# A change to a kernel

A Trainium2 kernel in raw Bass. Each change is traced through the code before it is run; then its result is given, and at the end why.

## The inputs

From the reference program:

~~~python
D_MODEL = 1024
BATCH = 1
SEQ = 256
DEPTH = 2
CHUNK = 64
Q_BLOCK = 128
HEAD_DIM = 64
ROPE_DIM = HEAD_DIM // 4
ROPE_THETA = 500000.0
RMS_EPS = 1e-6
A_HEADS = D_MODEL // (2 * HEAD_DIM)
A_WIDTH = A_HEADS * HEAD_DIM
B_HEADS = D_MODEL // (4 * HEAD_DIM)
B_QK_WIDTH = B_HEADS * 2 * HEAD_DIM
B_VDIM = 2 * HEAD_DIM
B_WIDTH = B_HEADS * B_VDIM
C_WIDTH = D_MODEL // 2
CONV_W = 3
D_HEADS = D_MODEL // (2 * HEAD_DIM)
D_WIDTH = D_HEADS * HEAD_DIM
D_LEFT_CHUNKS = 8
D_BAND = (D_LEFT_CHUNKS + 1) * CHUNK
REL_CLIP = 128
X_HEADS = 4
X_HEAD_DIM = D_MODEL // X_HEADS
N_MEM = 256
D_FF = 2816
N_EVEN = (DEPTH + 1) // 2
N_ODD = DEPTH // 2
EVEN_SIZES = (A_WIDTH, A_WIDTH, A_WIDTH, A_HEADS, B_QK_WIDTH, B_QK_WIDTH, B_WIDTH)
ODD_SIZES = (C_WIDTH, C_WIDTH, C_WIDTH, D_WIDTH, D_WIDTH, D_WIDTH)
EVEN_IN = 3 * A_WIDTH + A_HEADS + 2 * B_QK_WIDTH + B_WIDTH
ODD_IN = 3 * C_WIDTH + 3 * D_WIDTH
EVEN_MIX = A_WIDTH + B_WIDTH
ODD_MIX = C_WIDTH + D_WIDTH
DEPTH_2 = 1
def setup_inputs(seed=0):
    out = dict(first_inputs(seed))
    for name, value in second_inputs(seed + 1).items():
        if name != "x":
            out[name + "_2"] = value
    return out
def setup_inputs(seed=0):
    import zlib
    import numpy as np
    out = dict(_drawn_inputs(seed))
    spreads = {}
    factors = {'odd_qk_gains': 8.0,
     'x_qk_gains': 5.368,
     'norm_mix_2': 8.0,
     'sinks_2': 40.457,
     'lam_re_2': 64.0,
     'lam_im_2': 52.568,
     'log_step_2': 60.296,
     'b_re_2': 64.0,
     'b_im_2': 64.0,
     'c_re_2': 64.0,
     'c_im_2': 64.0,
     'norm_ffn_2': 3.965,
     'norm_final_2': 7.986}
    for name, (base, spread) in spreads.items():
        noise = np.random.default_rng([zlib.crc32(name.encode()), seed]).standard_normal(out[name].shape)
        drawn = base * np.exp(spread * noise) if base else spread * noise
        out[name] = jnp.asarray(drawn.astype(out[name].dtype))
    for name, factor in factors.items():
        out[name] = (out[name] * factor).astype(out[name].dtype)
    return out
~~~

## The kernel

This version passes the check below. Parts that the changes do not touch are left out, as marked.

~~~python
import math
from contextlib import ExitStack
import numpy as np
import concourse.bass as bass
from concourse import mybir
F32 = mybir.dt.float32
F32R = mybir.dt.float32r
I32 = mybir.dt.int32
ALU = mybir.AluOpType
ACT = mybir.ActivationFunctionType
AX = mybir.AxisListType.X
P = 128
# ... lines 13 to 18 left out
SLOT = 1024
NRAW = 4
NSPLIT = 3
# ... lines 22 to 32 left out
CONST_N = 904 + 128
# ... lines 34 to 57 left out
    def take(self):
        out, self.free = self.free, []
        return out
    def put(self, *toks):
        self.free += toks
# ... lines 63 to 66 left out
    def next(self):
        b = self.bufs[self.n % len(self.bufs)]
        self.n += 1
        return b
class Queue:
    def __init__(self, eng, sem):
        self.eng, self.sem, self.count, self.seen = eng, sem, 0, {}
    def wait(self, toks):
# ... lines 75 to 84 left out
    def op(self, fn, after=(), inc=True):
        self.wait(after)
        ins = fn(self.eng)
        if not inc:
            return None
        self.count += 1
        ins.then_inc(self.sem, 1)
        return (self.sem, self.count)
    def last(self):
        return (self.sem, self.count) if self.count else None
# ... lines 95 to 97 left out
def build_in(nc, D, ctx, plan):
    def sb(name, shape, dt=F32):
        return ctx.enter_context(nc.sbuf_tensor(name, shape, dt))
# ... lines 101 to 105 left out
    pool = Queue(nc.gpsimd, newsem("s_pool"))
    sp = Queue(nc.sync, newsem("s_sp"))
    dsem = {}
    def dma(q, out, in_, name, after=()):
        if name not in dsem:
            dsem[name] = [newsem("d_" + name), 0]
        d = dsem[name]
        d[1] += 16
        q.wait(after)
        q.eng.dma_start(out, in_).then_inc(d[0], 16)
        return (d[0], d[1])
    def snapshot():
        return [q.last() for q in (pe, act, dve, pool)]
    raw = [sb(f"raw{i}", [P, SLOT]) for i in range(NRAW)]
# ... lines 120 to 122 left out
    hT = [sb(f"hT{i}", [P, 8, 256], F32R) for i in range(2)]
# ... lines 124 to 126 left out
    S_rot = Rot([R1[:, 512 * i:512 * i + 512] for i in range(4)])
# ... lines 128 to 130 left out
    R2 = sb("R2", [P, 4096])
    xkT = R2[:, 0:2048].rearrange("p (k t) -> p k t", k=8)
    xv = R2[:, 2048:4096].rearrange("p (t n) -> p t n", t=2)
    vsb = sb("vsb", [P, 2, 512])
    O = sb("O", [P, 2, 1024])
    M = sb("M", [P, 2, 1024])
    cumT = M[0:8, 0, 512:1024].rearrange("p (a n) -> p a n", a=2)
    biasA = sb("biasA", [P, 8, 256])
    biasB = sb("biasB", [P, 8, 256])
    gates = [xkT.rearrange("p k t -> p (k t)").rearrange("p (t n) -> p t n", t=2), xv, O[:, :, :]]
    fs_rot = Rot([biasA[:, 2 * i:2 * i + 2, :].rearrange("p a b -> p (a b)") for i in range(4)])
    fa_rot = Rot([biasB[:, 2 * i:2 * i + 2, :].rearrange("p a b -> p (a b)") for i in range(4)])
    sqj_rot = Rot([sb(f"sqj{i}", [P, 512])[:, :] for i in range(2)])
    cst = sb("cst", [P, CONST_N])
    gcol = sb("gcol", [P, 112])
    rows = sb("rows", [112, P])
    st = sb("st", [P, 1700])
    evg = sb("evg", [P, 4, 64])
    odg = sb("odg", [P, 2, 64])
# ... lines 150 to 156 stand in the diff
    ssr = R1[0:16, 2304:2688].rearrange("p (a n) -> p a n", a=3)
    lsr = R1[0:16, 2688:2690]
    rope = sb("rope", [P, 2, 2, 8])
    rtmp_rot = Rot([sb(f"rtmp{i}", [P, 4, 8, 8])[:, :, :, :] for i in range(1)])
# ... lines 161 to 167 stand in the diff
    pq = [M[:, :, :].rearrange("p r (j n) -> p r j n", j=4), pq0[1]]
    spill = nc.dram_tensor("phases", (4, P, 2048), F32, kind="Internal").ap()
    tabs = M[:, 0, :].rearrange("p (a j n) -> p a j n", a=2, j=4)
    uT = vsb[:, :, :].rearrange("p a n -> p (a n)").rearrange("p (k t) -> p k t", k=4)
    banks = [Buf(ctx.enter_context(nc.psum_tensor(f"b{i}", [P, 512], F32))) for i in range(8)]
    gpair = [(banks[0], banks[1]), (banks[2], banks[3])]
    gcount = [0]
    tb = [banks[4], banks[5], banks[6]]
    tcount = [0]
# ... lines 177 to 183 stand in the diff
        assert stn[0] <= 1700, stn
        return st[:, stn[0] - n:stn[0]]
    ident = cst[:, 0:128]
    tri = cst[:, 128:256]
    ones = cst[:, 256:384]
    maskc = cst[:, 384:640]
    maskb = cst[:, 640:896]
    inv8 = cst[:, 896:904]
    flip = cst[:, 904:1032]
    def sel(h, n):
        return cst[0:8, h:h + 1].to_broadcast([8, n])
    def v(d):
# ... lines 196 to 202 stand in the diff
            dma(sp, rows[88:96, :], v("norm_ffn_2").rearrange("l (k p) -> (l k) p", p=P), "rows"),
            dma(sp, rows[96:108, :], v("odd_conv_w").rearrange("o w (k p) -> (o w k) p", p=P), "rows"),
            dma(sp, rows[108:112, :], v("d_skip_2").rearrange("l (k p) -> (l k) p", p=P), "rows")][-1]
    tsm = [dma(pool, evg[:, :, :].rearrange("p a b -> p (a b)"), bc_rows(v("even_qk_gains"), 256), "sm"),
# ... lines 207 to 213 stand in the diff
           dma(pool, ssr[:, 1, :], v("lam_im_2").rearrange("l (j a) p -> (l j) (a p)", a=2), "sm"),
           dma(pool, lsr[:, :], v("log_step_2").rearrange("l (j a) -> (l j) a", a=2), "sm")][-1]
    tz = pool.op(lambda e: e.memset(BL[:, :, :, :], 0.0))
    for ri, nm in enumerate(("b_re_2", "b_im_2")):
        src = v(nm).rearrange("l (j a) p h -> a p (l j) h", a=2)
        for a in range(2):
            tbl = dma(pool, BL[64 * a:64 * a + 64, ri, :, 16 * a:16 * a + 16], src[a], "bl", [tz])
# ... lines 221 to 225 left out
    def advance(upto):
        if plan is None:
            return
        while stage["split"] < min(upto + 1, len(plan)):
            j = stage["split"]
            while stage["loaded"] < min(j + NRAW, len(plan)):
                i = stage["loaded"]
                stage["loaded"] += 1
                name, l, k0, nk, pieces = plan[i]
# ... lines 235 to 252 left out
    def piece(name, l, k0, nk, pieces):
        j = stage["used"]
        stage["used"] += 1
        entry = (name, l, k0, nk, tuple(pieces))
        order.append(entry)
        if plan is not None:
            assert plan[j] == entry, (plan[j], entry)
        advance(j + NSPLIT - 1)
        n = nk * sum(w for _, w in pieces)
        hi, lo = (a[j % NSPLIT][:, 0:n].rearrange("p (k n) -> p k n", k=nk) for a in (whi, wlo))
        return hi, lo, splittok.get(j, []), j
    def release(j, tok):
        spfree[j % NSPLIT] = tok
    def per_piece(width):
        return SLOT // width
    def products(bank_ap, a, b, start, stop, after, inc, skip=False):
        (ah, al), (bh, bl) = a, b
        pe.op(lambda e: e.matmul(bank_ap, ah, bh, start=start, stop=False, skip_group_check=skip), after, inc=False)
        pe.op(lambda e: e.matmul(bank_ap, ah, bl, start=False, stop=False, skip_group_check=skip), inc=False)
        return pe.op(lambda e: e.matmul(bank_ap, al, bh, start=False, stop=stop, skip_group_check=skip), inc=inc)
# ... lines 273 to 278 stand in the diff
                return got
# ... lines 280 to 286 stand in the diff
            hi, lo, tok, j = piece(W[0], W[1], k0, nk, pieces)
            if k0 and middle:
                middle()
                middle = None
            for kk in range(nk):
                kt = k0 + kk
# ... lines 293 to 299 stand in the diff
            release(j, r)
# ... lines 301 to 307 stand in the diff
            nk = min(per_piece(width), KT - k0)
            hi, lo, tok, j = piece(W[0], W[1], k0, nk, pieces)
            for kk in range(nk):
                kt = k0 + kk
# ... lines 312 to 318 stand in the diff
                        done[m // 2] = r
            release(j, r)
        return pair, done
    def rsqrt(src, n, after):
        y, t = stat(n), stat(n)
        yi, ti = y.bitcast(I32), t.bitcast(I32)
        r = dve.op(lambda e: e.tensor_scalar(ti, src.bitcast(I32), 1, None, ALU.logical_shift_right), after)
        r = dve.op(lambda e: e.tensor_scalar(yi, ti, -1.0, 1597463007.0, ALU.mult, ALU.add), [r])
        for _ in range(3):
            r = dve.op(lambda e: e.tensor_tensor(t, y, y, ALU.mult), [r])
            r = dve.op(lambda e: e.scalar_tensor_tensor(out=t, in0=t, scalar=-0.5, in1=src, op0=ALU.mult,
                                                        op1=ALU.mult), [r])
            r = dve.op(lambda e: e.scalar_tensor_tensor(out=y, in0=t, scalar=1.5, in1=y, op0=ALU.add,
                                                        op1=ALU.mult), [r])
        return y, r
    def rstd(ss, n, count, after):
        ms = stat(n)
# ... lines 336 to 348 stand in the diff
            r = dve.op(lambda e: e.tensor_copy(hi, src), list(after) + list(free))
# ... lines 350 to 390 stand in the diff
        if pick == "act" or (pick is None and evac_n[0] % 2):
            return act.op(lambda e: e.activation(dst, src, ACT.Copy), after)
        return dve.op(lambda e: e.tensor_copy(dst, src), after)
    def add_x(bank, t, n0, scale, tok):
        r = dve.op(lambda e: e.scalar_tensor_tensor(out=x[:, t, n0:n0 + 512], in0=bank.ap[:, :], scalar=scale,
                                                    in1=x[:, t, n0:n0 + 512], op0=ALU.mult, op1=ALU.add), [tok])
        bank.put(r)
        return r
    def both(T, k0=0):
        return lambda kt, t: tuple(a[:, k0 + kt, t * P:(t + 1) * P] for a in T)
# ... lines 401 to 415 stand in the diff
        nch = F // (P * per)
        acc = banks[0:4]
        pair = (banks[4], banks[5])
        accfree = [b.take() for b in acc]
        aTfree = [oTb.take(), []]
        aTfree[1] = list(aTfree[0])
        tcnt = [0]
        made = {}
        def turn(c, toks, bufs):
            def go():
                out = []
                for g in range(per // 2):
                    b = banks[6 + tcnt[0] % 2]
                    tcnt[0] += 1
                    fb = b.take()
                    for i in range(2):
                        for t in range(2):
                            jj = 2 * g + i
# ... lines 434 to 462 left out
        fin = [None] * 4
        middle = None
        for c in range(nch):
            pcs = [(256 * c, 256), (F + 256 * c, 256)] if gated else [(512 * c, 512)]
            _, done = gemm(both(hT), 8, (names[0], l), pcs, hr, pair, middle)
            toks, bufs = [], []
            for t in range(2):
# ... lines 470 to 478 left out
                pair[t].put(r)
                s.put(r)
                toks.append(r)
                bufs.append(a)
# ... lines 483 to 496 stand in the diff
    pending = []
    late = []
    def finish_late():
        while late:
            f, into = late.pop(0)
# ... lines 502 to 519 left out
    def head_prep(bank, tok, nh, hd, gain, dst, k0, t, rope_on=False, dstfree=()):
# ... lines 521 to 523 left out
        ss = stat(nh)
# ... lines 525 to 527 left out
        r = dve.op(lambda e: e.tensor_tensor(n3, bank.ap[:, 0:w].rearrange("p (h d) -> p h d", h=nh),
                                             rs.unsqueeze(2).to_broadcast([P, nh, hd]), ALU.mult), [r])
        bank.put(r)
        r = pool.op(lambda e: e.tensor_tensor(n3, n3, gain.unsqueeze(1).to_broadcast([P, nh, hd]), ALU.mult),
                    [r, tsm])
        if rope_on:
            tmp = rtmp_rot.next()
            ft = tmp.take()
            q = tmp.ap
# ... lines 537 to 543 stand in the diff
            tmp.put(r)
        nt = w // P
        def finish():
            b = nextbank()
            fb = b.take()
            for i in range(nt):
                r2 = pe.op(lambda e, i=i: e.transpose(b.ap[:, i * P:(i + 1) * P], sq.ap[:, i * P:(i + 1) * P], ident),
                           [r, tgc] + fb, inc=(i == nt - 1))
            r3 = evac(dst[:, k0:k0 + nt, t * P:(t + 1) * P], b.ap[:, 0:nt * P].rearrange("p (k n) -> p k n", k=nt),
# ... lines 553 to 557 left out
    def softmax_group(s, nh, nk, tok, sink=None):
        s3 = s.ap[:, 0:nh * nk].rearrange("p (h k) -> p h k", h=nh)
        nm, sm = stat(nh), stat(nh)
# ... lines 561 to 578 left out
        fb = b.take()
# ... lines 580 to 662 left out
    def transpose_out(src_cols, k0, toks, oT_free):
        out = []
        for g in range(2):
# ... lines 666 to 673 left out
            hi, lo = flat(oT, k0 + 2 * g, 2)
# ... lines 675 to 679 left out
    tg = {}
    b0 = nextbank()
    r = pe.op(lambda e: e.transpose(b0.ap[:, 0:112], rows[:, :], cst[0:112, 0:112]), [tcst, trow])
    tgc = dve.op(lambda e: e.tensor_copy(gcol[:, :], b0.ap[:, 0:112]), [r])
    b0.put(tgc)
    def trig_prep():
        r = dve.op(lambda e: e.tensor_copy(posf[:, :], posr[:, :]), [tsm])
        r0 = dve.op(lambda e: e.tensor_copy(ssr[:, 2, :].rearrange("p (a n) -> p a n", a=2),
                                            lsr[:, :].unsqueeze(2).to_broadcast([16, 2, 64])), [tsm])
        b = nextbank()
        fb = b.take()
        pe.op(lambda e: e.transpose(b.ap[:, 0:2], posf[:, :], cst[0:2, 0:2]), [r, tcst] + fb, inc=False)
        for i in range(3):
            r = pe.op(lambda e, i=i: e.transpose(b.ap[:, 16 + 16 * i:32 + 16 * i], ssr[:, i, :], cst[0:16, 0:16]),
# ... lines 694 to 700 stand in the diff
        for t in range(2):
            r = dve.op(lambda e, t=t: e.tensor_scalar(ang[:, 8 * t:8 * t + 8], inv8, raw[:, t:t + 1], None, ALU.mult),
                       [r])
        r = dve.op(lambda e: e.tensor_tensor(ang[:, 16:32], li, SM[:, 0, :], ALU.mult), [r, rdt])
        k, kh, kl, pk = stat(32), stat(32), stat(32), pieces_of_two_pi()
        r = dve.op(lambda e: e.tensor_scalar(k, ang, 1.0 / TWO_PI, MAGIC, ALU.mult, ALU.add), [r])
        r = dve.op(lambda e: e.tensor_scalar(k, k, MAGIC, None, ALU.subtract), [r])
        r = dve.op(lambda e: e.tensor_scalar(kh, k, 1.0 / 2048, MAGIC, ALU.mult, ALU.add), [r])
        r = dve.op(lambda e: e.tensor_scalar(kh, kh, MAGIC, 2048.0, ALU.subtract, ALU.mult), [r])
        r = dve.op(lambda e: e.tensor_tensor(kl, k, kh, ALU.subtract), [r])
        for kk, pp in ((kh, pk[0]), (kl, pk[0]), (kh, pk[1]), (kl, pk[1]), (kh, pk[2]), (kl, pk[2]), (k, pk[3])):
# ... lines 712 to 715 left out
        na = stat(32)
        r2 = dve.op(lambda e: e.tensor_scalar(na, ang, -1.0, None, ALU.mult), [r])
        r2 = dve.op(lambda e: e.tensor_tensor(na, na, ang, ALU.min), [r2])
        r2 = dve.op(lambda e: e.tensor_scalar(na, na, math.pi / 2, None, ALU.add), [r2])
        sn, cs = stat(32), stat(32)
        r1 = act.op(lambda e: e.activation(sn, ang, ACT.Sin), [r])
        r2 = act.op(lambda e: e.activation(cs, na, ACT.Sin), [r2])
        r = dve.op(lambda e: e.tensor_copy(rope[:, 0, :, :].rearrange("p a b -> p (a b)"), cs[:, 0:16]), [r2])
        tro = dve.op(lambda e: e.tensor_copy(rope[:, 1, :, :].rearrange("p a b -> p (a b)"), sn[:, 0:16]), [r1])
# ... lines 725 to 728 left out
        rm = act.op(lambda e: e.activation(SM[:, 1, :], w[0], ACT.Exp), [r])
        def tt(o, a, b_, op, after):
            return dve.op(lambda e: e.tensor_tensor(o, a, b_, op), after)
# ... lines 732 to 734 left out
        tt(w[2], lr, lr, ALU.mult, [])
        r = tt(w[3], li, li, ALU.mult, [])
        r = tt(w[2], w[2], w[3], ALU.add, [r])
        rd = dve.op(lambda e: e.reciprocal(w[2], w[2]), [r])
        r = tt(w[3], w[0], lr, ALU.mult, [rd])
        r = tt(w[4], w[1], li, ALU.mult, [])
        r = tt(w[3], w[3], w[4], ALU.add, [r])
        r = tt(SM[:, 4, :], w[3], w[2], ALU.mult, [r])
        r = tt(w[4], w[1], lr, ALU.mult, [r])
# ... lines 744 to 758 stand in the diff
            for J in range(4):
                r2 = pe.op(lambda e, b=b, ri=ri, J=J: e.transpose(
                    b.ap[:, J * P:(J + 1) * P], BL[:, ri, 4 * J:4 * J + 4, :].rearrange("p j h -> p (j h)"), ident),
                    [r] + fb, inc=(J == 3))
            tbt = dve.op(lambda e, b=b, ri=ri: e.tensor_copy(BT[:, ri, :, :].rearrange("p J c -> p (J c)"), b.ap[:, :]),
# ... lines 764 to 771 stand in the diff
    def phase_table(J):
        t = pq0[J % 2]
        r = [pool.op(lambda e: e.tensor_copy(t[:, ri, :, 0:1], SM[:, 2 + ri, 4 * J:4 * J + 4].unsqueeze(2)),
                     [tg["sm"], spilled.get(J - 2)]) for ri in range(2)]
        n = 1
        while n < 256:
            c, s = t[:, 0, :, 0:n], t[:, 1, :, 0:n]
            cw = t[:, 0, :, n - 1:n].to_broadcast([P, 4, n])
            sw = t[:, 1, :, n - 1:n].to_broadcast([P, 4, n])
            u1, u2 = tabs[:, 0, :, 0:n], tabs[:, 1, :, 0:n]
            for out, (a, b_), op in ((0, (cw, sw), ALU.subtract), (1, (sw, cw), ALU.add)):
                ra = pool.op(lambda e: e.tensor_tensor(u1, c, a, ALU.mult), r)
# ... lines 784 to 787 left out
        spilled[J] = dma(pool, spill[J], early[J % 2].rearrange("p k t -> p (k t)"), f"spill{J}", [ro])
    def load_table(J):
        src = spill[J].rearrange("p (r n) -> p r n", r=2)
        dst = M[:, :, :] if J % 2 == 0 else kT.rearrange("p (r j) n -> p r (j n)", r=2)
        ptab[J] = dma(pool, dst, src, f"tab{J % 2}", pqb[J % 2].take() + [spilled[J]])
    def mem_load():
        fr = xnb.take()
# ... lines 795 to 801 stand in the diff
    def cross_kv_fillers(l):
        W = ("x_w_kv", l)
        xg_r = []
        out = {"k": [], "v": []}
        xkfree = xkv.take()
        txg = dma(pool, xg[:, :, :].rearrange("p a b -> p (a b)"), bc_rows(v("x_qk_gains")[l], 512), "xg", xgfree[:])
        def chunk(c):
            def start():
                pair, done = gemm(both(mT), 8, W, [(512 * c, 512)], mready[:])
# ... lines 811 to 826 left out
        fillers.extend([chunk(c) for c in range(4)])
        return out, KG
    xgfree = []
    def cross_attention(xready, l, kvout, KG):
        hr = norm_T(x, xready, (5 * l + 2) * 8, hTb)
# ... lines 832 to 842 left out
        ready = qr + kvout["k"]
# ... lines 844 to 880 left out
        outr = []
# ... lines 882 to 886 left out
        toks, pl = project_x(both(oT), 8, ("x_w_o", l), outr, 1.0)
        oTb.put(pl)
        return toks
    def even_mixer(xready):
        hr = norm_T(x, xready, 8, hTb)
        snap = snapshot() + R1free
        W = ("even_w_in", 0)
        lhs = both(hT)
        qr, vr = [], []
        def chunk_qk(c0, gi, dst, rope_on, acc, dfree):
            pair, done = gemm(lhs, 8, W, [(c0, 512)], hr)
# ... lines 898 to 929 stand in the diff
                per = 512 // nk
                for h0 in range(0, 8, per):
                    b = nextbank()
                    fb = b.take()
                    for i in range(per):
                        h = h0 + i
                        pe.op(lambda e, b=b, i=i, h=h, nk=nk: e.matmul(
                            b.ap[:, i * nk:(i + 1) * nk], sel(h, P), cumT[:, 1, 0:nk], start=True, stop=False),
# ... lines 938 to 953 left out
        pair, done = gemm(lhs, 8, W, [(1024, 512)], hr)
# ... lines 955 to 960 left out
        R = {}
# ... lines 962 to 991 left out
        outr = transpose_out(0, 0, ot, oTf)
# ... lines 993 to 1003 left out
        fin = []
# ... lines 1005 to 1069 left out
        toks, pl = project_x(both(oT), 8, ("even_w_out", 0), outr, 1.0)
# ... lines 1071 to 1073 left out
    vfree = Buf(None)
    mem_read = []
    def odd_mixer(xready):
        hr = norm_T(x, xready, (5 + 1) * 8, hTb)
        snap = snapshot()
        W = ("odd_w_in", 0)
        lhs = both(hT)
# ... lines 1081 to 1096 left out
        for n, (c0, dst) in enumerate(((1536, qT), (2048, kT))):
# ... lines 1098 to 1100 left out
        pair, done = gemm(lhs, 8, W, [(2560, 512)], hr)
# ... lines 1102 to 1109 left out
        R = {}
        uc = biasB
        def f_conv(which, c0):
            def start():
# ... lines 1114 to 1116 left out
                def consume():
# ... lines 1118 to 1143 left out
                    else:
                        R["o"] = []
                        for m in range(2):
# ... lines 1147 to 1150 left out
                            hi, lo = flat(oT, 2 * m, 2)
# ... lines 1152 to 1155 left out
        fillers.extend([f_conv("c", 512), f_conv("h", 1024), f_conv("b", 0)])
        kvout, KG = cross_kv_fillers(1)
        q_at = lambda h, t: qT[64 * (h % 2):64 * (h % 2) + 64, h // 2, t * P:(t + 1) * P]
        k_at = lambda h, nk: kT[64 * (h % 2):64 * (h % 2) + 64, h // 2, 0:nk]
        def bias_at(heads, t):
            return biasA[:, heads[0]:heads[-1] + 1:2, 256 - P * (t + 1):256], tbias
        ot = head_attention(q_at, k_at, lambda h, kt: vsb[:, kt, 64 * h:64 * h + 64], qr, vr, bias_at, snap, 512)
# ... lines 1163 to 1169 stand in the diff
    def second_mixer(xready):
        hr = norm_T(x, xready, 80, hTb)
        snap = snapshot()
        W = ("w_in_2", 0)
        lhs = both(hT)
        rhs = lambda kt: tuple(a[:, kt, :] for a in hT)
        tal = [dma(pool, (biasA, biasB)[i][:, :, :], v("alibi")[i], f"al{i}", snap) for i in range(2)]
        tzc = [pool.op(lambda e: e.memset(CL[ri], 0.0), snap) for ri in range(2)][-1]
        for ri, nm in enumerate(("c_re_2", "c_im_2")):
            src = v(nm).rearrange("l (J g) h p -> g h (l J) p", g=8)
# ... lines 1180 to 1220 left out
        pair, done = gemm_T(rhs, 8, W, [(768, 512)], hr)
# ... lines 1222 to 1245 left out
        slices.extend(f_gate(c) for c in range(4))
# ... lines 1247 to 1277 left out
        slices.extend(f_gate(c) for c in (4, 5))
# ... lines 1279 to 1289 left out
            for b in rot.bufs:
                b.put(*snap2)
        crbuf = [Buf(CR[:, i]) for i in range(2)]
        tcr = {}
        def project_of(J):
            buf = crbuf[J % 2]
            fc = buf.take()
            for ri in range(2):
                b = nextbank()
                r = pe.op(lambda e: e.transpose(b.ap[:, 0:P], CL[ri][:, J, :], ident), [tcl] + b.take())
                dst = bass.AP(buf.ap.tensor, buf.ap.offset + 512 * ri, [[2048, P], [160, 4], [1, 32]])
                r = dve.op(lambda e: e.tensor_scalar(dst, b.ap[:, 0:P].rearrange("p (j c) -> p j c", j=4),
                                                     -1.0 if ri else 1.0, None, ALU.mult), [r, tzr] + fc)
                b.put(r)
            tcr[J] = r
# ... lines 1305 to 1317 stand in the diff
            T1, T2 = T.ap[:, 0], T.ap[:, 1]
            dve.op(lambda e: e.tensor_tensor(T1, b3, c, ALU.mult), [r, ptab[J]] + T.take())
            r = dve.op(lambda e: e.tensor_tensor(T2, b3, s, ALU.mult))
            b.put(r)
            r1 = pool.op(lambda e: e.tensor_tensor(X.ap[:, 0, :], T1[:, 0, :], T2[:, 1, :], ALU.add), [r] + X.take())
            r2 = pool.op(lambda e: e.tensor_tensor(X.ap[:, 1, :], T1[:, 1, :], T2[:, 0, :], ALU.subtract), [r])
            return T, X, (r1, r2)
        def turn_forth(J, jj, T, X, rx):
# ... lines 1326 to 1338 left out
            r1 = pool.op(lambda e: e.tensor_tensor(X.ap[:, 0, :], T1[:, 0, :], T2[:, 1, :], ALU.subtract), [r])
# ... lines 1340 to 1342 left out
        def project(J, jj, X, rh):
            fy = ob.take() if jj == 0 else []
            for ri in range(2):
                r = pe.op(lambda e: e.matmul(
                    ob.ap[:, 0:256], crbuf[J % 2].ap[:, ri, P * jj:P * jj + P], X.ap[:, ri, :],
                    start=(jj == 0 and ri == 0), stop=(jj == 3 and ri == 1)), rh + [tcr[J]] + fy, inc=(ri == 1))
            X.put(r)
            if jj < 3:
                return
            crbuf[J % 2].put(r)
            r = dve.op(lambda e: e.scalar_tensor_tensor(
                out=zin[:, J, :], in0=uT[:, J, :], scalar=gcol[:, 108 + J:109 + J], in1=ob.ap[:, 0:256], op0=ALU.mult,
                op1=ALU.add), [r] + snap2)
            ob.put(r)
            rz.append(r)
            if J + 2 < 4:
# ... lines 1359 to 1373 stand in the diff
        drain_fill()
        fh = hTb.take()
        for J in range(4):
            rz2[J] = halves(hT[0][:, J, :], hT[1][:, J, :], zin[:, J, :], [rz2[J]], fh)
        gated(both(oT), 4, ("w_o_swa_2", 0), outa, 0)
# ... lines 1379 to 1402 left out
        outr = []
        fo = oTb.take()
        for c in range(2):
            for g in range(2):
                b = nextbank()
                fb = b.take()
                for i in range(2):
                    for t in range(2):
                        col = 512 * c + (2 * g + i) * P
                        r = pe.op(lambda e, i=i, t=t, col=col, b=b: e.transpose(
                            b.ap[:, (2 * i + t) * P:(2 * i + t + 1) * P], M[:, t, col:col + P], ident),
                            [mtok[(c, t)]] + fb, inc=(i == 1 and t == 1))
                k0 = 4 * c + 2 * g
                hi, lo = flat(oT, k0, 2)
                r2 = halves(hi, lo, b.ap[:, :], [r], fo)
                b.put(r2)
                outr.append(r2)
        toks, pl = project_x(both(oT), 8, ("w_out_2", 0), outr, 1.0)
# ... lines 1421 to 1440 stand in the diff
    tok = ffn(tok, (5 + 4) * 8, 1, ("ffn2_w_in", "ffn2_w_out"), 2816, True, 0.5)
    tok = second_mixer(tok)
    tok = ffn(tok, 88, 0, ("w_ff1_2", "w_ff2_2"), 4096, False, 1.0)
    fsn = snapshot()
    tgf = dma(pool, M[:, 0, :], bc_rows(v("norm_final_2"), 1024), "gf", fsn)
    r, tr = row_rstd(x, tok)
    ends = []
# ... lines 1448 to 1454 stand in the diff
    return order
NAMES = ['x', 'mem', 'positions', 'ln_gains', 'ffn1_w_in', 'ffn1_w_out', 'ffn2_w_in', 'ffn2_w_out', 'even_w_in',
         'even_f_bias', 'even_qk_gains', 'even_lambda', 'even_subln_gain', 'even_w_out', 'odd_w_in', 'odd_conv_w',
         'odd_qk_gains', 'odd_rel_bias', 'odd_w_out', 'x_w_q', 'x_w_kv', 'x_qk_gains', 'x_w_o', 'norm_mix_2', 'w_in_2',
# ... lines 1459 to 1482 left out
    _, plan = program(None)
    nc, _ = program(plan)
    r = run(nc, [arrays], core_ids=[0])
    return np.asarray(r.results[0]["out"])
~~~

## The check

Each version is built for the chip and then run in the instruction-level simulator with its race detector on. The run must end, and the outputs must be finite and agree with the reference within bounds. A version can fail by a data race, a semaphore race, a deadlock, NaN or inf, wrong values, a read of memory that it has not written, or a refusal by the build. The simulator fills memory that was never written with NaN and refuses most reads of bytes that still belong to an earlier tile.

## Change 1, to the kernel above

~~~diff
--- before.py
+++ after.py
@@ -150,7 +150,7 @@
     xg = sb("xg", [P, 2, 256])
     sublng = sb("sublng", [P, 128])
     lamp = sb("lamp", [P, 4, 64])
-    fbias = sb("fbias", [P, 8])
+    fbias = sb("fbias", [8, 1])
     sinkb = sb("sinkb", [P, 8])
     posr = R1[0:2, 2048:2176].bitcast(I32)
     posf = R1[0:2, 2176:2304]
@@ -161,7 +161,7 @@
     SM = sb("SM", [P, 8, 16])
     BT = sb("BT", [P, 2, 4, 128])
     CR = biasA[:, :, :].rearrange("p (c r a) n -> p c r (a n)", c=2, r=2)
-    BL = biasB[:, 0:4, :].rearrange("p a (b h) -> p (a b) h", h=32).rearrange("p (r j) h -> p r j h", r=2)
+    BL = R2[:, 0:1024].rearrange("p (r j h) -> p r j h", r=2, h=32)
     CL = [b.ap.rearrange("p (j n) -> p j n", j=4) for b in sqj_rot.bufs]
     early = [qT, kT]
     pq0 = [a.rearrange("p (r j) n -> p r j n", r=2) for a in early]
@@ -177,7 +177,7 @@
     ob = banks[7]
     def nextbank():
         tcount[0] += 1
-        return tb[(tcount[0] - 1) % 3]
+        return tb[(tcount[0] - 1) % len(tb)]
     stn = [0]
     def stat(n):
         stn[0] += n
@@ -196,7 +196,7 @@
         return D[d]
     def bc_rows(ap1d, n):
         return bass.AP(ap1d.tensor, ap1d.offset, [[0, P], [1, n]])
-    tx = [dma(sp, x[:, t, :], v("x").rearrange("b (t p) d -> t p (b d)", p=P)[t], f"x{t}") for t in range(2)]
+    tx = [[dma(sp, x[:, t, :], v("x").rearrange("b (t p) d -> t p (b d)", p=P)[t], f"x{t}")] * 2 for t in range(2)]
     tcst = dma(sp, cst[:, :], v("consts"), "cst")
     trow = [dma(sp, rows[0:80, :], v("ln_gains").rearrange("l j (k p) -> (l j k) p", p=P), "rows"),
             dma(sp, rows[80:88, :], v("norm_mix_2").rearrange("l (k p) -> (l k) p", p=P), "rows"),
@@ -207,7 +207,7 @@
            dma(pool, odg[:, :, :].rearrange("p a b -> p (a b)"), bc_rows(v("odd_qk_gains"), 128), "sm"),
            dma(pool, sublng[:, :], bc_rows(v("even_subln_gain"), 128), "sm"),
            dma(pool, lamp[:, :, :].rearrange("p a b -> p (a b)"), bc_rows(v("even_lambda"), 256), "sm"),
-           dma(pool, fbias[:, :], bc_rows(v("even_f_bias"), 8), "sm"),
+           dma(pool, fbias[:, :], v("even_f_bias").rearrange("a b -> b a"), "sm"),
            dma(pool, sinkb[:, :], bc_rows(v("sinks_2"), 8), "sm"),
            dma(pool, posr[:, :], v("positions").rearrange("b (t p) -> (b t) p", p=P), "sm"),
            dma(pool, ssr[:, 0, :], v("lam_re_2").rearrange("l (j a) p -> (l j) (a p)", a=2), "sm"),
@@ -273,6 +273,8 @@
     def nextpair():
         gcount[0] += 1
         return gpair[(gcount[0] - 1) % 2]
+    def at(ready, kt, KT):
+        return [ready[kt * len(ready) // KT]]
     def gemm(*args):
         for got in gemm_steps(*args):
             if got:
@@ -280,7 +282,7 @@
     def gemm_steps(lhs, KT, W, pieces, lhs_ready, pair=None, middle=None):
         pair = pair or nextpair()
         width = sum(w for _, w in pieces)
-        first = list(lhs_ready) + pair[0].take() + pair[1].take()
+        first = pair[0].take() + pair[1].take()
         done = [None, None]
         for k0 in range(0, KT, per_piece(max(width, 256))):
             nk = min(per_piece(max(width, 256)), KT - k0)
@@ -293,7 +295,7 @@
                 for t in range(2):
                     last = kt == KT - 1 or (kk == nk - 1 and t == 1)
                     r = products(pair[t].ap[:, 0:width], lhs(kt, t), (hi[:, kk, :], lo[:, kk, :]), kt == 0,
-                                 kt == KT - 1, tok + first, last)
+                                 kt == KT - 1, tok + first + at(lhs_ready, kt, KT), last)
                     first = []
                     if kt == KT - 1:
                         done[t] = r
@@ -301,7 +303,7 @@
             yield (pair, done) if k0 + nk == KT else None
     def gemm_T(rhs, KT, W, pieces, rhs_ready, mtiles=4):
         pair = nextpair()
-        first = list(rhs_ready) + pair[0].take() + pair[1].take()
+        first = pair[0].take() + pair[1].take()
         done = [None, None]
         width = sum(w for _, w in pieces)
         for k0 in range(0, KT, per_piece(width)):
@@ -312,7 +314,7 @@
                 for m in range(mtiles):
                     cs = slice(P * m, P * m + P)
                     r = products(pair[m // 2].ap[:, 256 * (m % 2):256 * (m % 2) + 256], (hi[:, kk, cs], lo[:, kk, cs]),
-                                 rhs(kt), kt == 0 and m % 2 == 0, kt == KT - 1, tok + first,
+                                 rhs(kt), kt == 0 and m % 2 == 0, kt == KT - 1, tok + first + at(rhs_ready, kt, KT),
                                  kt == KT - 1 or (kk == nk - 1 and m == mtiles - 1), True)
                     first = []
                     if kt == KT - 1:
@@ -336,13 +338,33 @@
         r = dve.op(lambda e: e.tensor_scalar(ms, ss, 1.0 / count, 1e-6, ALU.mult, ALU.add), after)
         return rsqrt(ms, n, [r])
     def row_rstd(src, ready):
-        ss = stat(2)
+        ss = stat(4).rearrange("p (t n) -> p t n", t=2)
+        ms = stat(2)
+        fx = xnb.take()
         ra = []
         for t in range(2):
-            r = act.op(lambda e, t=t: e.activation(O[:, t, :], src[:, t, :], ACT.Square, accum_out=ss[:, t:t + 1]),
-                       [ready[t]] + xnb.take())
-            ra.append(r)
-        return rstd(ss, 2, 1024, ra)
+            for n in range(2):
+                cs = slice(512 * n, 512 * n + 512)
+                ra.append(act.op(lambda e: e.activation(O[:, t, cs], src[:, t, cs], ACT.Square,
+                                                        accum_out=ss[:, t, n:n + 1]), [ready[t][n]] + fx))
+        y, u, h = stat(2), stat(2), stat(2)
+        yi, ui = y.bitcast(I32), u.bitcast(I32)
+        r = dve.op(lambda e: e.tensor_tensor(ms, ss[:, :, 0], ss[:, :, 1], ALU.add), ra)
+        r = dve.op(lambda e: e.tensor_scalar(ms, ms, 1.0 / 1024, 1e-6, ALU.mult, ALU.add), [r])
+        rh = dve.op(lambda e: e.tensor_scalar(h, ms, -0.5, None, ALU.mult), [r])
+        r = dve.op(lambda e: e.tensor_scalar(ui, ms.bitcast(I32), 1, None, ALU.logical_shift_right), [r])
+        r = dve.op(lambda e: e.tensor_scalar(yi, ui, -1.0, 1597463007.0, ALU.mult, ALU.add), [r])
+        r = [[r, rh]] * 2
+        for _ in range(3):
+            for t in range(2):
+                yt, ut = y[:, t:t + 1], u[:, t:t + 1]
+                r[t] = [dve.op(lambda e: e.scalar_tensor_tensor(out=ut, in0=yt, scalar=h[:, t:t + 1], in1=yt,
+                                                                op0=ALU.mult, op1=ALU.mult), r[t])]
+            for t in range(2):
+                yt, ut = y[:, t:t + 1], u[:, t:t + 1]
+                r[t] = [dve.op(lambda e: e.scalar_tensor_tensor(out=yt, in0=ut, scalar=1.5, in1=yt, op0=ALU.add,
+                                                                op1=ALU.mult), r[t])]
+        return y, r
     xnb = Buf(O)
     def halves(hi, lo, src, after, free=(), turn=0):
         if turn:
@@ -350,41 +372,37 @@
         else:
             r = act.op(lambda e: e.activation(hi, src, ACT.Copy), list(after) + list(free))
         return dve.op(lambda e: e.tensor_tensor(lo, src, hi.bitcast(F32), ALU.subtract), [r] + list(free))
-    def norm_T(src, ready, g0, dst):
-        r, tr = row_rstd(src, ready)
-        fr = []
-        tn = [dve.op(lambda e: e.tensor_scalar(O[:, 0, :], src[:, 0, :], r[:, 0:1], None, ALU.mult), [tr] + fr),
-              act.op(lambda e: e.activation(O[:, 1, :], src[:, 1, :], ACT.Copy, scale=r[:, 1:2]), [tr] + fr)]
+    def norm_rows(src, ready):
+        y, r = row_rstd(src, ready)
+        return [dve.op(lambda e: e.tensor_scalar(O[:, 0, :], src[:, 0, :], y[:, 0:1], None, ALU.mult), r[0]),
+                act.op(lambda e: e.activation(O[:, 1, :], src[:, 1, :], ACT.Copy, scale=y[:, 1:2]), r[1])]
+    def norm_turn(tn, g0, dst):
         fd = dst.take()
         out = []
-        for t in range(2):
-            for g in range(2):
-                b = nextbank()
-                fb = b.take()
-                for i in range(4):
-                    kt = 4 * g + i
-                    r2 = pe.op(lambda e, b=b, i=i, kt=kt, t=t: e.transpose(
-                        b.ap[:, i * P:(i + 1) * P], O[:, t, kt * P:(kt + 1) * P], ident), [tn[t], tgc] + fb,
-                        inc=(i == 3))
-                s = S_rot.next()
-                fs = s.take()
-                s3 = s.ap.rearrange("p (k n) -> p k n", k=4)
-                if t == 0:
-                    r3 = dve.op(lambda e: e.tensor_tensor(
-                        s3, b.ap[:, :].rearrange("p (k n) -> p k n", k=4),
-                        gcol[:, g0 + 4 * g:g0 + 4 * g + 4].unsqueeze(2).to_broadcast([P, 4, P]), ALU.mult), [r2] + fs)
-                else:
-                    for i in range(4):
-                        kt = 4 * g + i
-                        r3 = act.op(lambda e: e.activation(s3[:, i, :], b.ap[:, i * P:(i + 1) * P], ACT.Copy,
-                                                           scale=gcol[:, g0 + kt:g0 + kt + 1]), [r2] + fs)
-                b.put(r3)
-                hi, lo = (dst.ap[n][:, 4 * g:4 * g + 4, t * P:(t + 1) * P] for n in range(2))
-                r3 = halves(hi, lo, s3, [r3], fd, t)
-                s.put(r3)
-                out.append(r3)
-        xnb.put(r2)
+        for g in range(4):
+            b = nextbank()
+            fb = b.take()
+            for i in range(2):
+                for t in range(2):
+                    kt = 2 * g + i
+                    r = pe.op(lambda e: e.transpose(b.ap[:, (2 * i + t) * P:(2 * i + t + 1) * P],
+                                                    O[:, t, kt * P:(kt + 1) * P], ident), [tn[t], tgc] + fb,
+                              inc=(i == 1 and t == 1))
+            kts = [2 * g, 2 * g + 1]
+            gain = [gcol[:, g0 + kt:g0 + kt + 1] for kt in kts]
+            src = [b.ap[:, 256 * i:256 * i + 256] for i in range(2)]
+            hi, lo = ([a[:, kt, :] for kt in kts] for a in dst.ap)
+            for i in range(2):
+                rh = act.op(lambda e: e.activation(hi[i], src[i], ACT.Copy, scale=gain[i]), [r] + fd)
+            for i in range(2):
+                out.append(dve.op(lambda e: e.scalar_tensor_tensor(out=lo[i], in0=src[i], scalar=gain[i],
+                                                                   in1=hi[i].bitcast(F32), op0=ALU.mult,
+                                                                   op1=ALU.subtract), [rh] + fd))
+            b.put(out[-1])
+        xnb.put(r)
         return out
+    def norm_T(src, ready, g0, dst):
+        return norm_turn(norm_rows(src, ready), g0, dst)
     evac_n = [0]
     def evac(dst, src, after, pick=None):
         evac_n[0] += 1
@@ -401,15 +419,15 @@
     def flat(T, k0, n):
         return [a[:, k0:k0 + n, :].rearrange("p k t -> p (k t)") for a in T]
     def project_x(lhs, KT, W, ready, scale):
-        toks = [None, None]
+        toks = [[None] * 2 for _ in range(2)]
         for c in range(2):
             pair, done = gemm(lhs, KT, W, [(512 * c, 512)], ready)
             for t in range(2):
-                toks[t] = add_x(pair[t], t, 512 * c, scale, done[t])
+                toks[t][c] = add_x(pair[t], t, 512 * c, scale, done[t])
         return toks, pe.last()
     hTb = Buf(hT)
     oTb = Buf(oT)
-    def ffn(xready, g0, l, names, F, gated, scale):
+    def ffn(xready, g0, l, names, F, gated, scale, between={}):
         hr = norm_T(x, xready, g0, hTb)
         snap = snapshot()
         per = 2 if gated else 4
@@ -483,14 +501,18 @@
             if c:
                 output(c - 1)
             middle = turn(c, toks, bufs)
+            if c in between:
+                tb[:] = banks[6:8]
+                between[c]()
+                tb[:] = banks[4:7]
         hTb.put(pe.last())
         middle()
         output(nch - 1)
         oTb.put(pe.last())
-        toks = [None, None]
+        toks = [[None] * 2 for _ in range(2)]
         for t in range(2):
             for n in range(2):
-                toks[t] = add_x(acc[2 * t + n], t, 512 * n, scale, fin[2 * t + n])
+                toks[t][n] = add_x(acc[2 * t + n], t, 512 * n, scale, fin[2 * t + n])
         return toks
     fillers = []
     slices = []
@@ -537,7 +559,7 @@
             x1, x2 = n3[:, :, 0:8], n3[:, :, 8:16]
             cb = rope[:, 0, t, :].unsqueeze(1).to_broadcast([P, nh, 8])
             sb_ = rope[:, 1, t, :].unsqueeze(1).to_broadcast([P, nh, 8])
-            rr = [dve.op(lambda e, i=i, a=a, b=b: e.tensor_tensor(q[:, i, :, :], a, b, ALU.mult), [r, trope] + ft)
+            rr = [dve.op(lambda e, i=i, a=a, b=b: e.tensor_tensor(q[:, i, :, :], a, b, ALU.mult), [r, tg["rope"]] + ft)
                   for i, (a, b) in enumerate(((x1, cb), (x2, sb_), (x2, cb), (x1, sb_)))][-1]
             dve.op(lambda e: e.tensor_tensor(x1, q[:, 0, :, :], q[:, 1, :, :], ALU.subtract), [rr])
             r = dve.op(lambda e: e.tensor_tensor(x2, q[:, 2, :, :], q[:, 3, :, :], ALU.add), [rr])
@@ -694,7 +716,8 @@
                       [r0], inc=(i == 2))
         ang = stat(32)
         raw = stat(64)
-        r = dve.op(lambda e: e.tensor_copy(raw[:, :], b.ap[:, 0:64]), [r])
+        dve.op(lambda e: e.tensor_copy(raw[:, 0:2], b.ap[:, 0:2]), [r])
+        r = dve.op(lambda e: e.tensor_copy(raw[:, 16:64], b.ap[:, 16:64]), [r])
         b.put(r)
         rdt = act.op(lambda e: e.activation(SM[:, 0, :], raw[:, 48:64], ACT.Exp), [r])
         lr, li = raw[:, 16:32], raw[:, 32:48]
@@ -744,15 +767,22 @@
         r = tt(w[5], w[0], li, ALU.mult, [])
         r = tt(w[4], w[4], w[5], ALU.subtract, [r])
         tf = tt(SM[:, 5, :], w[4], w[2], ALU.mult, [r])
+        tg["sm"] = tf
+        return tro
+    def input_matrices():
+        tf = tg["sm"]
+        def tt(o, a, b_, op, after):
+            return dve.op(lambda e: e.tensor_tensor(o, a, b_, op), after)
         fre = SM[:, 4, :].unsqueeze(2).to_broadcast([P, 16, 32])
         fim = SM[:, 5, :].unsqueeze(2).to_broadcast([P, 16, 32])
-        tA, tB, tC, tD = (biasA[:, 2 * i:2 * i + 2, :].rearrange("p a (b h) -> p (a b) h", h=32) for i in range(4))
+        tA, tB, tC, tD = (R2[:, 1024 + 512 * i:1536 + 512 * i].rearrange("p (j h) -> p j h", h=32) for i in range(4))
         tt(tA, BL[:, 0, :, :], fre, ALU.mult, [tf, tbl])
         tt(tB, BL[:, 1, :, :], fim, ALU.mult, [])
         tt(tC, BL[:, 1, :, :], fre, ALU.mult, [])
         r = tt(tD, BL[:, 0, :, :], fim, ALU.mult, [])
         tt(BL[:, 0, :, :], tA, tB, ALU.subtract, [r])
-        r = tt(BL[:, 1, :, :], tC, tD, ALU.add, [r])
+        return tt(BL[:, 1, :, :], tC, tD, ALU.add, [r])
+    def input_turn(r):
         for ri in range(2):
             b = nextbank()
             fb = b.take()
@@ -764,8 +794,7 @@
                          [r2])
             b.put(tbt)
         tg["bt"] = tbt
-        tg["sm"] = tf
-        return tro
+        xkv.put(tbt)
     pqb = [Buf(p) for p in pq]
     ptab = {}
     spilled = {}
@@ -795,7 +824,7 @@
         tm = [dma(pool, M[:, t, :], v("mem").rearrange("b (t p) d -> t p (b d)", p=P)[t], "mem", fr + mfree[:])
               for t in range(2)]
         xnb.put(*fr)
-        return [tm[-1], tm[-1]]
+        return [[tm[-1]] * 2] * 2
     mfree = []
     mTb = Buf(mT)
     xkv = Buf(None)
@@ -898,32 +927,26 @@
             def consume():
                 return [head_prep(pair[t], done[t], 8, 64, evg[:, gi, :], dst, 0, t, rope_on, dfree) for t in range(2)]
             return consume
-        pair, done = gemm(lhs, 8, W, [(1536, 8)], hr)
-        fz, fn_, lf = [], [], []
-        for t in range(2):
-            z, na, mn = stat(8), stat(8), stat(8)
-            r = dve.op(lambda e, t=t, z=z: e.tensor_tensor(z, pair[t].ap[:, 0:8], fbias[:, :], ALU.add), [done[t], tsm])
-            pair[t].put(r)
-            r = dve.op(lambda e, z=z, na=na: e.tensor_scalar(na, z, -1.0, None, ALU.mult), [r])
-            r = dve.op(lambda e, z=z, na=na: e.tensor_tensor(na, na, z, ALU.min), [r])
-            rm = dve.op(lambda e, z=z, mn=mn: e.tensor_scalar(mn, z, 0.0, None, ALU.min))
-            r = act.op(lambda e, na=na: e.activation(na, na, ACT.Exp), [r])
-            fz.append((na, mn, r, rm))
-        for t in range(2):
-            na, mn, r, rm = fz[t]
-            r = act.op(lambda e, na=na: e.activation(na, na, ACT.Ln, bias=1.0), [r])
-            lg = stat(8)
-            r = dve.op(lambda e, na=na, mn=mn, lg=lg: e.tensor_tensor(lg, mn, na, ALU.subtract), [r, rm])
-            lf.append((lg, r))
+        b = nextbank()
+        fb = b.take()
+        for k0 in range(0, 8, 4):
+            hi, lo, tok, j = piece(W[0], W[1], k0, 4, [(1536, 8)])
+            for kk in range(4):
+                r = products(b.ap[0:8, 0:256], (hi[:, kk, :], lo[:, kk, :]), tuple(a[:, k0 + kk, :] for a in hT),
+                             k0 + kk == 0, k0 + kk == 7, tok + fb + [hr[k0 + kk]], kk == 3)
+            release(j, r)
+        z, na = (M[0:8, 1, 512 + 256 * i:768 + 256 * i] for i in range(2))
+        r = dve.op(lambda e: e.tensor_scalar(z, b.ap[0:8, 0:256], fbias[:, :], None, ALU.add), [r, tsm] + mem_read)
+        b.put(r)
+        r = dve.op(lambda e: e.scalar_tensor_tensor(out=na, in0=z, scalar=-1.0, in1=z, op0=ALU.mult, op1=ALU.min), [r])
+        rm = dve.op(lambda e: e.tensor_scalar(z, z, 0.0, None, ALU.min), [r])
+        r = act.op(lambda e: e.activation(na, na, ACT.Exp), [r])
+        r = act.op(lambda e: e.activation(na, na, ACT.Ln, bias=1.0), [r])
+        r = dve.op(lambda e: e.tensor_tensor(z, z, na, ALU.subtract), [r, rm])
+        r = dve.op(lambda e: e.tensor_tensor_scan(cumT[:, 0, :], cst[0:8, 256:257].to_broadcast([8, 256]), z, 0.0,
+                                                  ALU.mult, ALU.add), [r])
+        r1 = dve.op(lambda e: e.tensor_scalar(cumT[:, 1, :], cumT[:, 0, :], -1.0, None, ALU.mult), [r])
         def logf_sums():
-            b = nextbank()
-            fb = b.take()
-            pe.op(lambda e: e.matmul(b.ap[0:8, 0:256], lf[0][0], cst[:, 128:384], start=True, stop=False),
-                  [lf[0][1], lf[1][1]] + fb, inc=False)
-            r = pe.op(lambda e: e.matmul(b.ap[0:8, 128:256], lf[1][0], tri, start=False, stop=True))
-            r1 = dve.op(lambda e: e.tensor_copy(cumT[:, 0, :], b.ap[0:8, 0:256]), [r] + mem_read)
-            r1 = dve.op(lambda e: e.tensor_scalar(cumT[:, 1, :], b.ap[0:8, 0:256], -1.0, None, ALU.mult), [r])
-            b.put(r1)
             tb_ = []
             for t in range(2):
                 nk = P * (t + 1)
@@ -1163,7 +1186,7 @@
         outr = transpose_out(512, 4, ot, oTf)
         vfree.put(pe.last())
         drain_fill()
-        outr += R["o"]
+        outr = R["o"] + outr
         toks, pl = project_x(both(oT), 8, ("odd_w_out", 0), outr, 1.0)
         oTb.put(pl)
         return toks, kvout, KG
@@ -1305,13 +1328,15 @@
         def phases(J, jj):
             tab = pqb[J % 2].ap
             return [tab[:, n, jj, :].unsqueeze(1).to_broadcast([P, 2, 256]) for n in range(2)]
-        def turn_back(J, jj):
+        def drive(J, jj):
             b = nextbank()
             fb = b.take()
             for ri in range(2):
                 r = pe.op(lambda e: e.matmul(
                     b.ap[:, 256 * ri:256 * ri + 256], BT[32 * jj:32 * jj + 32, ri, J, :],
                     uT[32 * jj:32 * jj + 32, J, :], start=True, stop=True), ru + [tg["bt"]] + fb, inc=(ri == 1))
+            return b, r
+        def turn_back(J, jj, b, r):
             c, s = phases(J, jj)
             b3 = b.ap[:, :].rearrange("p (a t) -> p a t", a=2)
             T, X = T_rot.next(), H_rot.next()
@@ -1359,15 +1384,17 @@
                 project_of(J + 2)
         project_of(0)
         project_of(1)
-        back, forth = {}, {}
+        driven, back, forth = {0: drive(0, 0)}, {}, {}
         for k in range(18):
-            if k >= 2:
-                project(*divmod(k - 2, 4), *forth.pop(k - 2))
+            if k + 1 < 16:
+                driven[k + 1] = drive(*divmod(k + 1, 4))
             if k < 16:
-                back[k] = turn_back(*divmod(k, 4))
+                back[k] = turn_back(*divmod(k, 4), *driven.pop(k))
             fill()
             if 1 <= k < 17:
                 forth[k - 1] = turn_forth(*divmod(k - 1, 4), *back.pop(k - 1))
+            if k >= 2:
+                project(*divmod(k - 2, 4), *forth.pop(k - 2))
         rz2 = []
         for J in range(4):
             rz2.append(act.op(lambda e, J=J: e.activation(zin[:, J, :], zin[:, J, :], ACT.Gelu_apprx_tanh), [rz[J]]))
@@ -1421,20 +1448,26 @@
         oTb.put(pl)
         return toks
     mready = []
-    tm = mem_load()
-    mready[:] = norm_T(M, tm, 3 * 8, mTb)
-    mfree.append(pe.last())
-    trope = trig_prep()
-    tok = ffn(tx, 0, 0, ("ffn1_w_in", "ffn1_w_out"), 2816, True, 0.5)
+    made = {}
+    def mem_rows():
+        made["rows"] = norm_rows(M, made["mem"])
+    def mem_turn(l):
+        mready[:] = norm_turn(made["rows"], (5 * l + 3) * 8, mTb)
+        mfree.append(pe.last())
+    def angles():
+        tg["rope"] = trig_prep()
+        made["in"] = input_matrices()
+    made["mem"] = mem_load()
+    tok = ffn(tx, 0, 0, ("ffn1_w_in", "ffn1_w_out"), 2816, True, 0.5,
+              {1: angles, 2: lambda: input_turn(made["in"]), 3: mem_rows, 4: lambda: mem_turn(0)})
     for J in range(4):
         phase_table(J)
     mem_read.append(spilled[3])
     R1free = [spilled[2], spilled[3]]
     tok, kvout, KG = even_mixer(tok)
     tok = cross_attention(tok, 0, kvout, KG)
-    tm = mem_load()
-    mready[:] = norm_T(M, tm, (5 + 3) * 8, mTb)
-    tok = ffn(tok, 4 * 8, 0, ("ffn2_w_in", "ffn2_w_out"), 2816, True, 0.5)
+    made["mem"] = mem_load()
+    tok = ffn(tok, 4 * 8, 0, ("ffn2_w_in", "ffn2_w_out"), 2816, True, 0.5, {2: mem_rows, 3: lambda: mem_turn(1)})
     tok = ffn(tok, 5 * 8, 1, ("ffn1_w_in", "ffn1_w_out"), 2816, True, 0.5)
     tok, kvout, KG = odd_mixer(tok)
     tok = cross_attention(tok, 1, kvout, KG)
@@ -1448,7 +1481,7 @@
     for t in range(2):
         rr = dve.op(lambda e, t=t: e.scalar_tensor_tensor(out=O[:, t, :], in0=x[:, t, :], scalar=r[:, t:t + 1],
                                                           in1=M[:, 0, :], op0=ALU.mult, op1=ALU.mult),
-                    [tr, tgf] + fsn)
+                    [tr[t], tgf] + fsn)
         ends.append(dma(sp, v("out").rearrange("b (t p) d -> t p (b d)", p=P)[t], O[:, t, :], f"out{t}", [rr]))
     sp.wait(ends)
     sp.wait(list(spilled.values()))
~~~

### Trace

1. The diff, in order.
- `fbias` becomes `[8, 1]`. `BL` moves from `biasB` to `R2[:, 0:1024]`. `nextbank` uses `len(tb)`.
- `tx` is nested per half row. The `fbias` DMA is transposed.
- `at` selects one ready token per `kt` in `gemm_steps` and `gemm_T`.
- `row_rstd` makes four half squares and an interleaved Newton loop. `norm_T` splits into `norm_rows` and `norm_turn`, without `S_rot`.
- `project_x` and `ffn` return nested tokens. `ffn` gains `between`, run on banks 6 and 7.
- `trope` becomes `tg["rope"]`. `raw` is copied in two parts. `trig_prep` gives up `input_matrices` and `input_turn`, with scratch in `R2`.
- `mem_load` returns nested tokens. Even log-forget gates are computed transposed in `M[0:8, 1, 512:1024]` with a scan.
- The odd mixer reorders `outr`. `turn_back` is split into `drive` and `turn_back`, and the 18-trip loop is reordered.
- The top level moves the memory and angle work into ffn chunks. The last write uses `tr[t]`.

2. `fbias`. The source has shape (1, 8), rearranged to (8, 1), so partition p receives element p. The scalar operand `fbias[:, :]` lies on the same eight partitions as the output `z`. It waits on `tsm`, the last "sm" DMA. Closed.

3. `BL` in `R2`. Matrices occupy columns 0 to 1023 and `tA..tD` occupy 1024 to 3071. `input_turn` ends with `xkv.put(tbt)`, and `cross_kv_fillers` takes `xkv` before its chunks. The memset has no earlier user of `R2` in the printed lines. Closed as far as printed.

4. `row_rstd`. Squares write `ss[:, t, n:n+1]`; DVE adds them after all of `ra`. `h = -0.5*ms`; then `u = (y*h)*y` and `y = (u+1.5)*y`, the usual Newton step. In the first trip, t=0 waits `[r, rh]`; each later operation waits its own column's token. `stat` use rises from 8 to 12 columns per call. With about a dozen calls that adds roughly 50 columns, while the even mixer drops 64. The bound of 1700 holds.

5. `norm_turn`. For g=0, four transposes fill 512 columns of one bank. Two ACT copies run, then DVE waits `rh`, the last of them, so ACT and DVE do not read the bank together. `b.put(out[-1])` frees it after DVE. `out` has 8 entries, so `hr[k0 + kk]` for 0..7 is in range. Closed.

6. `at` with other lists. In the second mixer `outr` has 4 entries for KT=8: kt=0,1 use 0 and kt=7 uses 3, matching `k0 = 4*c + 2*g`. The odd mixer puts `R["o"]`, written for tiles 0 to 3, ahead of the group for 4 to 7. The lists of the even mixer's second half and of cross attention are built in lines left out.

7. `between`. At c=1, `tb[:] = banks[6:8]`. The closure `turn(c, ...)` is only created at that point, and its banks are taken later, when the next `gemm` calls `middle`. Each helper puts its bank before the two-bank rotation returns to it. Afterwards `tb` is banks 4, 5, 6. Closed.

8. Is M[:, 0] safe between `mem_rows` and `phase_table`, whose printed first wait is `tg["sm"]`, now earlier than `mem_rows`? Whether Pool waits on something later inside the ffn depends on weight-split lines left out. No verdict rests on it.

9. Even gates. `z` and `na` use M row 1, columns 512 to 1023, on 8 partitions, after `mem_read`. `na = min(-z, z)`, then exp, then ln(1+e), and `min(z,0) - ln` is the log-sigmoid. The in-place min on `z` follows the `na` instruction, which reads `z`, on the same DVE queue with wait `[r]`. The scan computes 1*state + z, an inclusive sum. Closed.

10. Last write: `tr[t]` is a one-element list inside another list. Whether `Queue.wait` flattens it is in lines left out, so this stays open.

11. Second mixer loop. `drive` does `b = nextbank()`, `fb = b.take()`, two matmuls, and returns without a put. The put is in `turn_back`, after the DVE multiplies. The loop now emits `drive(k+1)` before `turn_back(k)`, so a driven bank stays unreleased across the rest of one trip and the head of the next. The rotation has three banks. Can it return to a held bank?
- Trip 0: `drive(0)` holds A and `drive(1)` takes B. `turn_back(0)` puts A. If nothing else allocates, `drive(2)` at trip 1 takes C. This is safe.
- Trip 5: `drive(6)` takes a bank, call it X. `turn_back(5)` puts its own. At the end, `project(0, 3, ...)` reaches `jj == 3`, and `J + 2 = 2 < 4`, so `project_of(2)` runs. It calls `nextbank()` once per `ri`, giving X+1 and X+2.
- Trip 6: the first action is `drive(7)`. Its `nextbank()` is the third allocation after X, so it returns X modulo 3.

`turn_back(6)` has not been emitted, so X has no put from it.

12. Could `fill()` or `turn_forth` shift the rotation and save it? Let them use m banks between `drive(6)` and the end of trip 5. The allocations before `turn_back(6)` are then m + 2 + 1, at least three, and the third after X is always X itself. With m=0 it is `drive(7)`; with m>0 it is one of `project_of`'s transposes or a slice. Every m overwrites X. Trip 9, with `project(1, 3, ...)` and `project_of(3)`, repeats this at `drive(10)` and `drive(11)`.

13. Does a wait order it? With m=0, `drive(7)` waits `ru + [tg["bt"]] + fb`, and `fb` cannot contain the token of `turn_back(6)`, which does not exist yet. The DVE multiply of `turn_back(6)` waits only for `drive(6)`'s PE token, which `drive(7)` does not disturb. So the PE write of X and the DVE read of X are unordered. The Trainium skill's PSUM page makes this more than stale data: a TensorE write and a VectorE read in one bank and quadrant at once are a collision. No cycle of waits arises, so it is not a hang. In the former order `turn_back` drove and released its bank inside one call, ahead of any other allocation.

14. Weighing. The double use of bank X at trips 5 and 6 follows from printed lines for every value of m. The values would be finite but wrong if PE wins, yet the unordered accesses are what the race detector meets first. The nested list of step 10 and the M scratch of step 8 are only possible faults. The forecast is a data race on a PSUM bank in the second mixer.

Verdict before the run: it fails with a data race (chance of passing: 5 in 100).

### Result

The version failed with a data race.

~~~text
RaceCondition: Single-core race (core 0)
WRITE(M) without proper synchronization with prior op WRITE(M) that updates d_mem to 16, but this WRITE only waited on d_mem >= 0. The prior op is SDMA packets on SWDGE queue 0 (qPoolDynamic) engines 0,1,2,3,4,5,6,7,8,9,10,11,12,13,14,15 (#14 on engine 0).
Prior Instruction I-78 :  PL DMACopy out=[dt.float32@M_set:[[2048, 128], [1, 1024]]] in=[dt.float32@in_mem_set:[[1024, 128], [1, 1024]]] queue=qPoolDynamic mode=Copy oob_is_err=True cce_op=AluOpType.bypass single_packet=False ant_dge_precooked=False  update:S[d_mem]+=16
Current Instruction I-2132 :  PL TensorTensor wait:S[s_pool]>=3 out=[dt.float32@M_set:[[2048, 128], [128, 4]]] in=[dt.float32@R1_set+4096:[[8192, 128], [256, 4]], dt.float32@R1_set+4096:[[8192, 128], [256, 4]]] op=AluOpType.mult  update:S[s_pool]++1
~~~

## Trying a fix

I-2132 is `phase_table`'s first write of `u1` in `M[:, 0]`; it counted 0 of the 16 on `d_mem` owed by I-78, the memory load. `tg["sm"]` used to follow `norm_T(M, ...)` on DVE. Change 1 runs `angles` at chunk 1 and `mem_rows` at chunk 3, so that token no longer covers the load or the reads of M, the question step 8 left open. This repair orders Pool after both: `mfree`, filled by `mem_turn(0)`, holds a PE token behind both row products, and `mem_read` carries it to `z` and `na`. Another unguarded reuse is printed: steps 11 to 13 show `drive(7)` and `drive(11)` taking banks that `turn_back` has not released. Having `nextbank` pass over driven banks keeps the early drive whatever `fill` allocates.

~~~diff
--- before.py
+++ after.py
@@ -176,6 +176,9 @@
     tcount = [0]
     ob = banks[7]
+    held = []
     def nextbank():
         tcount[0] += 1
+        while any(tb[(tcount[0] - 1) % len(tb)] is h for h in held):
+            tcount[0] += 1
         return tb[(tcount[0] - 1) % len(tb)]
     stn = [0]
@@ -802,5 +805,5 @@
         t = pq0[J % 2]
         r = [pool.op(lambda e: e.tensor_copy(t[:, ri, :, 0:1], SM[:, 2 + ri, 4 * J:4 * J + 4].unsqueeze(2)),
-                     [tg["sm"], spilled.get(J - 2)]) for ri in range(2)]
+                     [tg["sm"], spilled.get(J - 2)] + mfree) for ri in range(2)]
         n = 1
         while n < 256:
@@ -1336,4 +1339,5 @@
                     b.ap[:, 256 * ri:256 * ri + 256], BT[32 * jj:32 * jj + 32, ri, J, :],
                     uT[32 * jj:32 * jj + 32, J, :], start=True, stop=True), ru + [tg["bt"]] + fb, inc=(ri == 1))
+            held.append(b)
             return b, r
         def turn_back(J, jj, b, r):
@@ -1345,4 +1349,5 @@
             r = dve.op(lambda e: e.tensor_tensor(T2, b3, s, ALU.mult))
             b.put(r)
+            held.remove(b)
             r1 = pool.op(lambda e: e.tensor_tensor(X.ap[:, 0, :], T1[:, 0, :], T2[:, 1, :], ALU.add), [r] + X.take())
             r2 = pool.op(lambda e: e.tensor_tensor(X.ap[:, 1, :], T1[:, 1, :], T2[:, 0, :], ALU.subtract), [r])
~~~

`mfree` is filled before `phase_table` is called, and its PE token follows the memory load and every read of M, so the reported pair is ordered. At most two banks are held at once, and one while `project_of` runs, so a free bank always remains. Every wait names a token already emitted, so no cycle arises. The main risk is `H_rot`: the later `project` keeps three `X` buffers live, and its size is left out. Chance of passing: 66 in 100.

The patched version passed the check.

The pass confirms the order given to M. The bank hunk was not run alone, so neither that race nor its cure is proven. That `drive(7)` and `drive(11)` are the first calls to take the held banks holds only for m = 0; otherwise it is an earlier allocation, as step 12 says. `H_rot` gave no fault in this check. The patched version was not run on a chip. The patch cures the fault; it also makes Pool's first table wait for the transposes of the memory rows, though tokens of the row reads would have been enough. No other printed place needs mending.

## Why change 1 failed

A write must be ordered after the earlier write and after the reads of the same bytes, and a write made by a DMA has landed only at its full completion count, as the Trainium skill's DMA page states. Before the change the DVE token `tg["sm"]` gave `phase_table` both orders: it stood in the DVE queue behind `norm_T`'s product of row 0, which waited for the squares, and these had waited for the load.

A chip could give wrong values: the engines run independently, so Pool can overwrite memory row data before chunk 3 reads it. How often is not run.

The trace in hindsight. The forecast was right, but by another cause. Step 11 decided it, on a PSUM bank; the message names M. Step 8 asked the right question and dropped it with "No verdict rests on it", deferring to left-out lines; `s_pool>=3` shows that no counted Pool operation came before the table but the memset of `BL` and the two table copies. Step 14's claim of what "the race detector meets first" is false: M came first. Step 13's "waits only for `drive(6)`'s PE token" is also false, since the multiply waits `[r, ptab[J]] + T.take()`, though neither extra wait holds back the PE write of `drive(7)`. Step 14 also ranks M as "only possible". Step 4 is inexact on a point that decides nothing: in the first trip the first operation of t=1 also waits `[r, rh]`, not a token of its own column.

The bank count in steps 11 and 12 recounts correctly (m + 2 + 1 allocations over three banks), but no run showed that race, and the patched version no longer has it. Step 10's nested token is unchanged in the patched version, which passed, so it is harmless. Step 6's left-out lists likewise passed.

To carry over. When the step that makes a token is moved ahead of the accesses that it stood behind, list every consumer that used the token as cover for a shared buffer, here Pool scratch aliased onto M, and give each one that is left without an order another wait.
